# A change to a kernel

A Trainium2 kernel in Tile. Each change is traced through the code before it is run; then its result is given, and at the end why.

## The inputs

From the reference program:

~~~python
D_MODEL = 1024
BATCH = 1
SEQ = 1024
DEPTH = 2
ROPE_THETA = 10000.0
NORM_EPS = 1e-6
QBLK = 128
NEG = -1e30
A_HEADS = 6
A_HEAD_DIM = 64
A_CONFIGS = ((128, 1), (512, 4), (2048, 16))
B_HEADS = 6
B_NOPE = 64
B_ROPE = 32
B_V = 64
B_Q_LORA = 384
B_KV_LORA = 128
C_HEADS = 4
C_QK = 32
C_V = 2 * C_QK
C_SUBLN_EPS = 1e-5
A_WIDTH = A_HEADS * A_HEAD_DIM
B_WIDTH = B_HEADS * B_V
C_WIDTH = C_HEADS * C_V
MIX_WIDTH = A_WIDTH + B_WIDTH + C_WIDTH
IN_SPLITS = (A_WIDTH, A_WIDTH, A_WIDTH,
             B_Q_LORA, B_KV_LORA, B_ROPE,
             C_HEADS * 2 * C_QK, C_HEADS * 2 * C_QK, C_WIDTH)
IN_COLS = int(sum(IN_SPLITS))
D_FF = 4 * D_MODEL
kernel_name = "hybrid_dilated_mla_diffattn_block"
_drawn_inputs = setup_inputs
def setup_inputs(seed: int = 0) -> dict:
    key = jax.random.key(seed)
    ks = jax.random.split(key, 16)
    def nrm(k, shape, fan):
        return jax.random.normal(k, shape, jnp.float32) * (fan ** -0.5)
    def gain(k, shape):
        return 1.0 + 0.02 * jax.random.normal(k, shape, jnp.float32)
    return {
        "x": jax.random.normal(ks[0], (BATCH, SEQ, D_MODEL), jnp.float32),
        "ln1_g": gain(ks[1], (DEPTH, D_MODEL)),
        "w_in": nrm(ks[2], (DEPTH, D_MODEL, IN_COLS), D_MODEL),
        "mla_q_norm_g": gain(ks[3], (DEPTH, B_Q_LORA)),
        "mla_w_uq": nrm(ks[4], (DEPTH, B_Q_LORA, B_HEADS * (B_NOPE + B_ROPE)), B_Q_LORA),
        "mla_kv_norm_g": gain(ks[5], (DEPTH, B_KV_LORA)),
        "mla_w_ukv": nrm(ks[6], (DEPTH, B_KV_LORA, B_HEADS * (B_NOPE + B_V)), B_KV_LORA),
        "diff_lambda": 0.1 * jax.random.normal(ks[7], (DEPTH, 4, C_QK), jnp.float32),
        "diff_subln_g": gain(ks[8], (DEPTH, C_V)),
        "w_o": nrm(ks[9], (DEPTH, MIX_WIDTH, D_MODEL), MIX_WIDTH),
        "ln2_g": gain(ks[10], (DEPTH, D_MODEL)),
        "w_up": nrm(ks[11], (DEPTH, D_MODEL, D_FF), D_MODEL),
        "w_down": nrm(ks[12], (DEPTH, D_FF, D_MODEL), D_FF),
        "final_g": gain(ks[13], (D_MODEL,)),
    }
def setup_inputs(seed=0):
    import zlib
    import numpy as np
    out = dict(_drawn_inputs(seed))
    spreads = {}
    factors = {'ln1_g': 3.273,
     'mla_q_norm_g': 8.0,
     'mla_kv_norm_g': 8.0,
     'diff_subln_g': 5.413,
     'final_g': 2.725}
    for name, (base, spread) in spreads.items():
        noise = np.random.default_rng([zlib.crc32(name.encode()), seed]).standard_normal(out[name].shape)
        drawn = base * np.exp(spread * noise) if base else spread * noise
        out[name] = jnp.asarray(drawn.astype(out[name].dtype))
    for name, factor in factors.items():
        out[name] = (out[name] * factor).astype(out[name].dtype)
    return out
~~~

## The kernel

This version passes the check below. Parts that the changes do not touch are left out, as marked.

~~~python
import math
from contextlib import ExitStack
import numpy as np
import concourse.bass as bass
import concourse.tile as tile
from concourse import mybir
from concourse._compat import with_exitstack
F32 = mybir.dt.float32
F32R = mybir.dt.float32r
I32 = mybir.dt.int32
AF = mybir.ActivationFunctionType
ALU = mybir.AluOpType
AX = mybir.AxisListType
P = 128
S = 1024
D = 1024
NT = 8
DEPTH = 2
DFF = 4096
QA, KA, VA, CQ, CKV, KR, QC, KC, VC = 0, 384, 768, 1152, 1536, 1664, 1696, 1952, 2208
SC_A = 64 ** -0.5
SC_B = 96 ** -0.5
# ... lines 23 to 32 stand in the diff
    ctx: ExitStack,
    tc: tile.TileContext,
    x, ln1_g, w_in, q_norm_g, w_uq, kv_norm_g, w_ukv, diff_lambda, subln_g,
    w_o, ln2_g, w_up, w_down, final_g,
    c_ident, c_ropea, c_ropeb, c_maska, c_maskc,
    out,
):
# ... lines 40 to 44 left out
    dram = ctx.enter_context(tc.tile_pool(name="dram", bufs=1, space=bass.MemoryType.DRAM))
    def tl(tag, shape, name, dt=F32):
        assert 4 * math.prod(shape[1:]) <= SLOTS[tag][0]
        return pool.tile(shape, dt, tag=tag, bufs=SLOTS[tag][1], name=name)
    def b4(shape, name, dt=F32):
        return tl("big", shape, name, dt)
    def bank(tag, name):
        return psum.tile([P, 512], F32, tag=tag, bufs=BANKS[tag], name=name)
# ... lines 53 to 62 stand in the diff
        return sm.tile(shape, F32, tag=name, bufs=bufs, name=name)
    def hi_pool(o, i, scale=1.0):
        if isinstance(scale, float):
            nc.gpsimd.tensor_scalar(o, i, scale, 0.0, ALU.mult, ALU.add)
        else:
            nc.gpsimd.tensor_scalar(o, i, scale, 1.0, ALU.mult, ALU.mult)
    def hi_act(o, i, scale=1.0):
        nc.scalar.activation(o, i, AF.Copy, scale=scale)
    def lo_dve(o, i, h, scale=None):
        if scale is None:
            nc.vector.tensor_tensor(out=o, in0=i, in1=h.bitcast(F32), op=ALU.subtract)
        else:
            nc.vector.scalar_tensor_tensor(o, i, scale, h.bitcast(F32), ALU.mult, ALU.subtract)
    def lo_pool(o, i, h):
        nc.gpsimd.tensor_tensor(out=o, in0=i, in1=h.bitcast(F32), op=ALU.subtract)
    def evac(dst, src, on_act, scale=None):
        if on_act:
            nc.scalar.activation(dst, src, AF.Copy, scale=1.0 if scale is None else scale)
        elif scale is None:
            nc.vector.tensor_copy(dst, src)
        else:
            nc.vector.tensor_scalar(dst, src, scale, None, ALU.mult)
    def mm(o, a, b, start, stop):
        nc.tensor.matmul(o, a, b, start=start, stop=stop, skip_group_check=True)
    def mm3(o, ah, al, bh, bl, start, stop):
        mm(o, ah, bh, start, False)
        mm(o, ah, bl, False, False)
        mm(o, al, bh, False, stop)
    def bcast_row(ap, n):
        return ap.rearrange("(o n) -> o n", o=1).broadcast_to([P, n])
    def cols(src, n, name, bufs=2):
        t = one([P, n], name, bufs)
        nc.sync.dma_start(t, src.rearrange("(k p) -> p k", p=P))
        return t
# ... lines 97 to 102 stand in the diff
        nc.vector.tensor_scalar(v, ssq, 1.0 / n, eps, ALU.mult, ALU.add)
        ai = a.bitcast(I32)
        nc.vector.tensor_single_scalar(ai, v.bitcast(I32), 1, ALU.logical_shift_right)
        nc.vector.tensor_scalar(y.bitcast(I32), ai, -1, 0x5F3759DF, ALU.mult, ALU.add)
        for _ in range(3):
            nc.vector.tensor_tensor(out=a, in0=y, in1=y, op=ALU.mult)
            nc.vector.tensor_tensor(out=a, in0=a, in1=v, op=ALU.mult)
            nc.vector.tensor_scalar(a, a, -0.5, 1.5, ALU.mult, ALU.add)
            nc.vector.tensor_tensor(out=y, in0=y, in1=a, op=ALU.mult)
    def rope(t3, u, cos, s1, s2, h):
        nc.vector.tensor_tensor(out=u[..., 0:h], in0=t3[..., h:], in1=s1, op=ALU.mult)
        nc.vector.tensor_tensor(out=u[..., h:], in0=t3[..., 0:h], in1=s2, op=ALU.mult)
# ... lines 115 to 132 stand in the diff
        lam_init = 0.8 - 0.6 * math.exp(-0.3 * L)
        ss1 = one([P, 8], "ss1")
        hh, hl = [], []
        for t in range(NT):
            if xs is None:
                xt = b4([P, D], f"x_{L}_{t}")
                nc.sync.dma_start(xt, x[0, t * P:(t + 1) * P, :])
# ... lines 140 to 148 stand in the diff
                    nc.tensor.transpose(pt[:, d * P:(d + 1) * P], xt[:, (4 * q + d) * P:(4 * q + d + 1) * P], ident)
                av = a[:, 4 * q:4 * q + 4, :].rearrange("p a b -> p (a b)")
                bv = b[:, 4 * q:4 * q + 4, :].rearrange("p a b -> p (a b)")
# ... lines 152 to 255 stand in the diff
                for j in range(4):
                    nc.tensor.transpose(pt[:, j * P:(j + 1) * P], src(4 * q + j), ident)
                evac(dst[:, q * 512:(q + 1) * 512], pt, on_act[q])
        def make_v(vsrc, par, nm):
            v = tl("stk", [P, NT, P], f"vhl_{nm}", F32R)
            vh = v[:, :, 64 * par:64 * par + 64]
            vl = v[:, :, 64 - 64 * par:128 - 64 * par]
            hi_pool(vh, vsrc)
# ... lines 264 to 277 stand in the diff
                        n = max(256, m)
# ... lines 279 to 285 stand in the diff
                    nc.scalar.activation(p, p, AF.Exp, bias=mx, scale=-1.0, accum_out=tot)
                    if prev is None:
                        if coef is None:
                            nc.vector.reciprocal(w[:, 3:4], tot)
                            nc.gpsimd.tensor_scalar(p, p, w[:, 3:4], 1.0, ALU.mult, ALU.mult)
                        prev = p
                    else:
                        nc.vector.reciprocal(w[:, 3:4], tot)
                        nc.vector.scalar_tensor_tensor(w[:, 4:5], w[:, 3:4], hd["tot"][0][:, i], coef, ALU.mult, ALU.mult)
                        nc.vector.scalar_tensor_tensor(prev, p, w[:, 4:5], prev, ALU.mult, ALU.add)
                Ps.append(prev)
# ... lines 297 to 340 stand in the diff
            qs = tl("stk", [P, S], f"qs_{nm}", F32R)
            transp(qs, lambda t: q2[:, t, :].bitcast(F32), f"q{nm}")
            k1s = tl("stk", [P, S], f"k1s_{nm}", F32R)
# ... lines 344 to 366 stand in the diff
            qb = [b4([P, 4, 2, 96], f"qb_{nm}_{z}") for z in range(2)]
            kb = [b4([P, 4, 2, 96], f"kb_{nm}_{z}") for z in range(2)]
            vb = b4([P, NT, P], f"vb_{nm}")
            for z in range(2):
                for j in range(2):
                    hi_pool(kb[z][:, :, j, 64:96], krt[:, 4 * z:4 * z + 4, :])
            for t in range(NT):
                a = lath[t // 2][:, t % 2]
# ... lines 375 to 381 stand in the diff
                evac(qb[z][:, tz].rearrange("p a b -> p (a b)"), pq[:, 0:192], True, rq)
                kv = pq[:, 256:512].rearrange("p (h d) -> p h d", h=2)
                evac(kb[z][:, tz, :, 0:64], kv[:, :, 0:64], False, rk)
                evac(vb[:, t, :].rearrange("p (h d) -> p h d", h=2), kv[:, :, 64:128], t % 2, rk)
            for z in range(2):
                u = tl("ms", [P, 4, 2, 32], f"rpq_{nm}_{z}")
                ts_ = slice(4 * z, 4 * z + 4)
                bc = lambda w, a, b: ropeb[:, w, ts_, a:b].unsqueeze(2).broadcast_to([P, 4, 2, b - a])
                rope(qb[z][:, :, :, 64:96], u, bc(0, 0, 32), bc(1, 0, 16), bc(1, 16, 32), 16)
            return qb, kb, vb
        def prep_b(h):
# ... lines 393 to 395 left out
            hs = []
            for src, w in ((qb, "q"), (kb, "k")):
                h_ = tl("stk", [P, S], f"{w}h_{nm}", F32R)
                l_ = tl("stk", [P, S], f"{w}l_{nm}", F32R)
                for q in range(2):
                    pt = bank("x", f"pt{w}_{nm}_{q}")
                    for z in range(4):
                        nc.tensor.transpose(pt[:96, z * P:(z + 1) * P], src[q][:, z, j, :], ident)
                    cs = slice(q * 512, (q + 1) * 512)
                    hi_act(h_[:96, cs], pt[:96, :])
# ... lines 406 to 412 stand in the diff
            dl = st(f"dl_{L}")
            dlt = one([P, 4, 32], "dlt", 1)
            nc.sync.dma_start(dlt.rearrange("p a b -> p (a b)"), bcast_row(diff_lambda[L].rearrange("a b -> (a b)"), 128))
            dlp = one([P, 2, 32], "dlp", 1)
# ... lines 417 to 421 left out
            nlam = one([P, 1], "nlam")
            nc.vector.tensor_scalar(nlam, dl[:, 4:5], -lam_init, None, ALU.add)
            sg = one([P, 1], "sg")
            for j in range(2):
                nc.sync.dma_start(sg[64 * j:64 * j + 64, :], subln_g[L].rearrange("(p o) -> p o", o=1))
            sg2 = one([P, 1], "sg2")
            nc.vector.tensor_scalar(sg2, sg, 1.0 - lam_init, None, ALU.mult)
# ... lines 429 to 434 stand in the diff
            if par == 0:
                cst[i] = one([P, NT, 2, 2], "tot")
            tot = cst[i]
            maps = []
# ... lines 439 to 445 stand in the diff
                    lo_ix = (2, 3) if w == "q" else (1, 3)
                    for z in hi_ix:
                        hi_pool(r4[:, :, z, :], s2)
                    lo_pool(r4[:, :, lo_ix[0], :], s2, r4[:, :, 0, :])
                    hi_pool(r4[:, :, lo_ix[1], :], r4[:, :, lo_ix[0], :].bitcast(F32))
                    d = tl("stk", [P, S], f"{w}s_{nm}{m}", F32R)
                    transp(d, lambda t: r4[:, t].rearrange("p a b -> p (a b)").bitcast(F32), f"{w}t{nm}{m}")
                    sts_.append(d)
                maps.append(([(sts_[0], sts_[1])], cst["nlam"]))
            def fin(g, o):
                o_sum(g, o, 6 + i, par, nm)
                if par == 0:
                    return
                of = mix_tile(6 + i)[:, g * 512:(g + 1) * 512]
                pt = bank("x", f"ct_{nm}_{g}")
                for t in range(4):
                    nc.tensor.transpose(pt[:, t * P:(t + 1) * P], of[:, t * P:(t + 1) * P], ident)
                sq = tl("ms", [P, 8, 64], f"csq_{nm}_{g}")
                nc.scalar.activation(sq.rearrange("p a b -> p (a b)"), pt, AF.Square)
                r = st(f"cr_{nm}_{g}")
                nc.vector.tensor_reduce(out=r[:, 0:8], in_=sq, axis=AX.X, op=ALU.add)
                ri = st(f"ci_{nm}_{g}")[:, 0:8]
                nc.vector.reciprocal(ri.rearrange("p (a b) -> p a b", b=2), tot[:, 4 * g:4 * g + 4, 0, :])
                nc.vector.tensor_tensor(out=r[:, 0:8], in0=r[:, 0:8], in1=ri, op=ALU.mult)
                nc.vector.tensor_tensor(out=r[:, 0:8], in0=r[:, 0:8], in1=ri, op=ALU.mult)
                rstd_of(r[:, 8:16], r[:, 0:8], 64, 1e-5, 8, f"c{nm}{g}")
                nc.vector.tensor_tensor(out=r[:, 8:16], in0=r[:, 8:16], in1=ri, op=ALU.mult)
                nc.vector.tensor_tensor(out=sq, in0=pt.rearrange("p (a b) -> p a b", b=64),
                                        in1=r[:, 8:16].unsqueeze(2).broadcast_to([P, 8, 64]), op=ALU.mult)
                pb = bank("x", f"cb_{nm}_{g}")
# ... lines 476 to 499 stand in the diff
            xt = b4([P, D], f"xr_{L}_{t}")
            src = x[0] if L == 0 else x_dram
            nc.sync.dma_start(xt, src[t * P:(t + 1) * P, :])
            xs.append(xt)
        g2 = cols(ln2_g[L], 8, "g2")
# ... lines 505 to 522 stand in the diff
                for c in range(2):
# ... lines 524 to 537 stand in the diff
                    pt = su(f"ptu_{L}_{tp}_{dp}")
                    for d in range(2):
                        for j in range(2):
                            nc.tensor.transpose(pt[:, (2 * d + j) * P:(2 * d + j + 1) * P],
                                                xs[2 * tp + j][:, (2 * dp + d) * P:(2 * dp + d + 1) * P], ident)
                    for d in range(2):
                        dd = 2 * dp + d
                        hi_act(uh[dd][:, cs], pt[:, d * 256:(d + 1) * 256], g2[:, dd:dd + 1])
                        lo_dve(ul[dd][:, cs], pt[:, d * 256:(d + 1) * 256], uh[dd][:, cs], g2[:, dd:dd + 1])
                for j in range(2):
                    sumsq(ss2[:, 2 * tp + j:2 * tp + j + 1], xs[2 * tp + j], f"u{L}{tp}{j}")
        r2 = one([P, 8], "r2")
        v2 = one([P, 8], "v2")
# ... lines 551 to 558 stand in the diff
                    ah, al = res[f]
# ... lines 560 to 567 stand in the diff
                    nc.scalar.activation(r, r, AF.Square)
                    hi_pool(ah[:, cs], r)
# ... lines 570 to 584 stand in the diff
            an = up(c + 1) if c < 15 else None
            down(c, a)
            a = an
    gf = b4([P, D], "gf")
    nc.sync.dma_start(gf, bcast_row(final_g, D))
    for t in range(NT):
        sq = st(f"fsq_{t}")
        sumsq(sq[:, 0:1], xs[t], f"f{t}")
        rstd_of(sq[:, 1:2], sq[:, 0:1], D, 1e-6, 1, f"fin{t}")
        y = b4([P, D], f"y_{t}")
# ... lines 595 to 599 left out
def _constants():
    def tables(dim):
        half = dim // 2
        e = (np.arange(half, dtype=np.float32) / np.float32(half)).astype(np.float64)
        inv = (np.float32(1.0) / np.power(10000.0, e).astype(np.float32)).astype(np.float32)
        ang = (np.arange(S, dtype=np.float32)[:, None] * inv[None, :]).astype(np.float64)
        c, s = np.cos(ang), np.sin(ang)
        return np.stack([np.concatenate([c, c], 1), np.concatenate([-s, s], 1)]).astype(np.float32)
    q = np.arange(P)[:, None, None]
    b = np.arange(NT)[None, :, None]
    k = np.arange(P)[None, None, :]
    dist = (NT - 1 - b) * P + q - k
    mult = (dist <= 128).astype(np.int64) + ((dist % 4 == 0) & (dist <= 512)) + (dist % 16 == 0)
    mult = np.where(dist >= 0, mult, 0)
# ... lines 614 to 620 stand in the diff
    import concourse.tile as _tile
    from concourse import mybir as _mybir
# ... lines 623 to 625 left out
    given = [(n, _np.ascontiguousarray(inputs[n])) for n in _INS]
    given += [(f"const{i}", c) for i, c in enumerate(_constants())]
    for name, a in given:
        arrays[f"in_{name}_dram"] = a
        args.append(nc.dram_tensor(f"in_{name}_dram", a.shape, _mybir.dt.from_np(a.dtype), kind="ExternalInput").ap())
    for i, (shape, dtype) in enumerate(_OUTS):
        dt = _mybir.dt.from_np(_np.dtype(dtype))
        args.append(nc.dram_tensor(f"out_{i}_dram", shape, dt, kind="ExternalOutput").ap())
# ... lines 634 to 638 left out
~~~

## The check

Each version is built for the chip and then run in the instruction-level simulator with its race detector on. The run must end, and the outputs must be finite and agree with the reference within bounds. A version can fail by a data race, a semaphore race, a deadlock, NaN or inf, wrong values, a read of memory that it has not written, or a refusal by the build. The simulator fills memory that was never written with NaN and refuses most reads of bytes that still belong to an earlier tile. Tile gives a tile its slot at its first write; tiles of one tag take their slots in the order in which the code first writes them, while other ready work may be reordered; a deadlock over slots is found when the kernel is built. The race detector takes semaphore waits and drains, with what follows from them, as order. Queue order serves between TensorE's matmuls and transposes, except in the row-tile case below; on another engine it does not order a compute instruction's write after an earlier compute instruction's read, whatever the distance. It also counts as data races, when nothing orders them, two engines on one PSUM bank and 32-partition quadrant, reads included; two matmuls from different row tiles of one tiling mode into one bank and quadrant; and two Pool instructions in which different Q7 cores both read or both write the same 16 partitions, the cores being counted from each operand's start partition. A wait on an engine's compute instruction covers its earlier compute instructions. Most reads of SBUF or PSUM bytes last written under another tensor's name are refused, padding included.

## Change 1, to the kernel above

~~~diff
--- before.py
+++ after.py
@@ -23,10 +23,10 @@
 SC_C = 32 ** -0.5
 BIG = 3.0e38
 SLOTS = {
-    "big": (4096, 24), "stk": (4096, 10), "p4": (4096, 8),
-    "p2": (2048, 6), "pp": (2048, 6), "oo": (2048, 2), "ms": (2048, 2),
+    "ht": (4096, 8), "hs": (4096, 2), "big": (4096, 11), "w": (2048, 16), "p2": (2048, 3),
+    "pw": (4096, 5), "stk": (4096, 9), "pp": (2048, 6), "oo": (2048, 2), "ms": (2048, 2),
 }
-BANKS = {"s": 3, "pt": 2, "x": 2, "o": 1}
+BANKS = {"s": 3, "pt": 2, "x": 1, "o": 1, "f": 1}
 TC_ARGS = dict(schedule_with_timeline_sim=True)
 @with_exitstack
 def tile_trunk(
@@ -53,10 +53,13 @@
     turn = [0, 0]
     def su(name):
         turn[0] += 1
-        return bank(("pt", "x")[turn[0] % 2], name)
+        return bank(("pt", "x", "pt")[turn[0] % 3], name)
     def ss(name):
         turn[1] += 1
-        return bank(("s", "s", "s", "o")[turn[1] % 4], name)
+        return bank(("s", "s", "s", "o", "f")[turn[1] % 5], name)
+    def sx(name):
+        turn[0] += 1
+        return bank(("x", "f")[turn[0] % 2], name)
     def st(name, n=16):
         return sm.tile([P, 16], F32, tag="st", name=name)
     def one(shape, name, bufs=2):
@@ -97,6 +100,9 @@
     ident = cp.tile([P, P], F32, name="ident")
     nc.sync.dma_start(ident, c_ident)
     x_dram = dram.tile([S, D], F32, name="x_dram")
+    hl_dram = dram.tile([DEPTH * NT, P, D], F32, name="hl_dram")
+    cq_dram = dram.tile([DEPTH * S, 512], F32, name="cq_dram")
+    mix_dram = dram.tile([DEPTH * D, S], F32, name="mix_dram")
     def rstd_of(y, ssq, n, eps, w, nm):
         v = st(f"v_{nm}")[:, :w]
         a = st(f"a_{nm}")[:, :w]
@@ -115,18 +121,16 @@
         nc.vector.tensor_tensor(out=t3, in0=t3, in1=cos, op=ALU.mult)
         nc.vector.tensor_tensor(out=t3, in0=t3, in1=u, op=ALU.add)
     def sumsq(acc, src, nm, n=D):
-        junk = tl("p4" if n > 512 else "ms", [P, n], f"jk_{nm}")
+        junk = tl("pw" if n > 512 else "ms", [P, n], f"jk_{nm}")
         nc.scalar.activation(junk, src, AF.Square, accum_out=acc)
-    def split(tag, src, shape, nm, scale=None, raw_tag="p2"):
-        h = tl(tag, shape, f"h_{nm}", F32R)
-        l = tl(tag, shape, f"l_{nm}", F32R)
-        m = shape[1] // 2
-        for z in range(2):
-            cs = slice(z * m, (z + 1) * m)
-            raw = tl(raw_tag, [P, m] + shape[2:], f"r_{nm}_{z}")
-            nc.sync.dma_start(raw, src[:, cs])
-            hi_pool(h[:, cs], raw, 1.0 if scale is None else scale)
-            lo_dve(l[:, cs], raw, h[:, cs], scale)
+    def split(src, nm, scale=None, shape=None):
+        shape = shape or [P, 512]
+        h = tl("w", shape, f"h_{nm}", F32R)
+        l = tl("w", shape, f"l_{nm}", F32R)
+        raw = tl("p2", shape, f"r_{nm}")
+        nc.sync.dma_start(raw, src)
+        hi_pool(h, raw, 1.0 if scale is None else scale)
+        lo_dve(l, raw, h, scale)
         return h, l
     xs = None
     for L in range(DEPTH):
@@ -140,9 +144,8 @@
             else:
                 xt = xs[t]
                 nc.sync.dma_start(x_dram[t * P:(t + 1) * P, :], xt)
-            tg = "stk" if t < 5 else "p4"
-            a = tl(tg, [P, 8, P], f"hh_{L}_{t}", F32R)
-            b = tl(tg, [P, 8, P], f"hl_{L}_{t}", F32R)
+            a = tl("ht", [P, 8, P], f"hh_{L}_{t}", F32R)
+            b = tl("stk", [P, 8, P], f"hl_{L}_{t}", F32R)
             for q in range(2):
                 pt = su(f"ptx_{L}_{t}_{q}")
                 for d in range(4):
@@ -152,104 +155,122 @@
                 hi_act(av, pt)
                 lo_dve(bv, pt, av)
             sumsq(ss1[:, t:t + 1], xt, f"x{L}{t}")
+            nc.sync.dma_start(hl_dram[L * NT + t].rearrange("p (a b) -> p a b", a=8), b.bitcast(F32))
             hh.append(a)
             hl.append(b)
         xs = None
         r1 = one([P, 8], "r1")
         g1 = cols(ln1_g[L], 8, "g1")
         rstd_of(r1, ss1, D, 1e-6, 8, f"n1{L}")
-        qa = [b4([P, NT, P], f"qa_{L}_{i}") for i in range(3)]
-        ka = [b4([P, NT, P], f"ka_{L}_{i}") for i in range(3)]
-        va = [b4([P, NT, P], f"va_{L}_{i}") for i in range(3)]
-        qc = [b4([P, NT, P], f"qc_{L}_{i}") for i in range(2)]
-        kc = [b4([P, NT, P], f"kc_{L}_{i}") for i in range(2)]
-        vc = [b4([P, NT, P], f"vc_{L}_{i}") for i in range(2)]
+        heads = {}
         krt = one([P, NT, 32], "krt", 1)
-        cqb = [b4([P, 2, 512], f"cqb_{L}_{t}") for t in range(4)]
-        def evac_heads(dst, ps, t, n):
-            for i in range(n):
-                evac(dst[i][:, t, :], ps[:, i * P:(i + 1) * P], i % 2 == 0, r1[:, t:t + 1])
+        ropeb = one([P, 2, NT, 32], "ropeb", 1)
+        nc.sync.dma_start(ropeb, c_ropeb.rearrange("c (t p) d -> p c t d", p=P))
+        maskc = one([P, 512], "maskc", 1)
+        nc.sync.dma_start(maskc, c_maskc)
         ropea = b4([P, 2, NT, 64], f"ropea_{L}")
         nc.sync.dma_start(ropea, c_ropea.rearrange("c (t p) d -> p c t d", p=P))
-        ropeb = b4([P, 2, NT, 32], f"ropeb_{L}")
-        nc.sync.dma_start(ropeb, c_ropeb.rearrange("c (t p) d -> p c t d", p=P))
         maska = b4([P, S], f"maska_{L}")
         nc.sync.dma_start(maska, c_maska)
-        maskc = b4([P, S], f"maskc_{L}")
-        nc.sync.dma_start(maskc, c_maskc)
-        def rope_heads(tiles, tab, nh, hd, nm):
-            for i, src in enumerate(tiles):
-                for t2 in range(4):
-                    u = tl("oo", [P, 2, nh, hd], f"ru_{L}_{nm}_{i}_{t2}")
-                    ts_ = slice(2 * t2, 2 * t2 + 2)
-                    t3 = src[:, ts_, :].rearrange("p t (h d) -> p t h d", h=nh)
-                    bc = lambda z, a, b: tab[:, z, ts_, a:b].unsqueeze(2).broadcast_to([P, 2, nh, b - a])
-                    h = hd // 2
-                    rope(t3, u, bc(0, 0, hd), bc(1, 0, h), bc(1, h, hd), h)
+        def rope_heads(src, t2, tab, nh, hd, nm):
+            u = tl("oo", [P, 2, nh, hd], f"ru_{L}_{nm}_{t2}")
+            ts_ = slice(2 * t2, 2 * t2 + 2)
+            t3 = src[:, ts_, :].rearrange("p t (h d) -> p t h d", h=nh)
+            bc = lambda z, a, b: tab[:, z, ts_, a:b].unsqueeze(2).broadcast_to([P, 2, nh, b - a])
+            h = hd // 2
+            rope(t3, u, bc(0, 0, hd), bc(1, 0, h), bc(1, h, hd), h)
+        def evac_token(ci, outs, ps, t):
+            for j, dst in enumerate(outs):
+                w = dst.shape[-1]
+                evac(dst[:, t, :], ps[:, j * P:j * P + w], j % 2 == 0, r1[:, t:t + 1])
+            if t % 2:
+                tab, nh, hd = (ropea, 2, 64) if ci[0] == "A" else (ropeb, 4, 32)
+                for j in range(2):
+                    rope_heads(outs[j], t // 2, tab, nh, hd, f"{ci}{j}")
+        def pieces(ci):
+            i = int(ci[1])
+            if ci[0] == "A":
+                cols_ = [QA + i * P, KA + i * P, VA + i * P]
+            else:
+                cols_ = [QC + i * P, KC + i * P, VC + i * P]
+            heads[ci] = [b4([P, NT, P], f"{w}_{L}_{ci}") for w in "qkv"]
+            return cols_, heads[ci]
+        def load_cols(raw, k, cols_):
+            for j, c0 in enumerate(cols_):
+                w = 32 if c0 == KR else P
+                nc.sync.dma_start(raw[:, j * P:j * P + w], w_in[L, k * P:(k + 1) * P, c0:c0 + w])
+        cols_, outs = pieces("C0")
+        cols_, outs = cols_ + [KR], outs + [krt]
+        pts = [bank(tg, f"pj_{L}_{z}")[:, :416] for z, tg in enumerate(("s", "pt", "x", "s", "pt", "s", "o", "f"))]
+        for k in range(8):
+            raw = tl("pp", [P, 416], f"wr_{L}_{k}")
+            load_cols(raw, k, cols_)
+            wh = tl("pp", [P, 416], f"wh_{L}_{k}", F32R)
+            wl = tl("pp", [P, 416], f"wl_{L}_{k}", F32R)
+            hi_pool(wh, raw, g1[:, k:k + 1])
+            lo_dve(wl, raw, wh, g1[:, k:k + 1])
+            for t in range(NT):
+                mm3(pts[t], hh[t][:, k, :], hl[t][:, k, :], wh, wl, k == 0, k == 7)
+        for t in range(NT):
+            evac_token("C0", outs, pts[t], t)
+        def filler():
+            for ci, bp in (("A0", 3), ("C1", 0), ("A1", 1), ("A2", 2)):
+                ws = []
+                cols_, outs = pieces(ci)
+                cols_ = cols_ + [CQ + bp * P]
+                cq = b4([P, NT, P], f"cq_{L}_{bp}")
+                outs = outs + [cq]
+                for k in range(8):
+                    raw = tl("p2", [P, 512], f"wr_{L}_{ci}_{k}")
+                    load_cols(raw, k, cols_)
+                    wh = tl("w", [P, 512], f"wh_{L}_{ci}_{k}", F32R)
+                    wl = tl("w", [P, 512], f"wl_{L}_{ci}_{k}", F32R)
+                    hi_pool(wh, raw, g1[:, k:k + 1])
+                    lo_dve(wl, raw, wh, g1[:, k:k + 1])
+                    ws.append((wh, wl))
+                for t in range(NT):
+                    hlt = tl("hs", [P, 8, P], f"hs_{L}_{ci}_{t}", F32R)
+                    nc.sync.dma_start(hlt.bitcast(F32), hl_dram[L * NT + t].rearrange("p (a b) -> p a b", a=8))
+                    ps = bank("f", f"pf_{L}_{ci}_{t}")
+                    for k in range(8):
+                        mm3(ps, hh[t][:, k, :], hlt[:, k, :], ws[k][0], ws[k][1], k == 0, k == 7)
+                    evac_token(ci, outs, ps, t)
+                    if t == NT - 1:
+                        nc.sync.dma_start(cq_dram[L * S:(L + 1) * S, bp * P:(bp + 1) * P].rearrange("(t p) c -> p t c", p=P), cq)
+                    yield
+        fill = filler()
         ssl = one([P, 16], "ssl")
         rl = one([P, 16], "rl")
-        def lat_stats():
-            for t in range(NT):
-                cc = cqb[t // 2][:, t % 2, :]
-                sumsq(ssl[:, t:t + 1], cc[:, 0:384], f"cq{L}{t}", 384)
-                sumsq(ssl[:, 8 + t:9 + t], cc[:, 384:512], f"ck{L}{t}", 128)
-            rstd_of(rl[:, 0:8], ssl[:, 0:8], 384, 1e-6, 8, f"lq{L}")
-            rstd_of(rl[:, 8:16], ssl[:, 8:16], 128, 1e-6, 8, f"lk{L}")
-            u = tl("oo", [P, NT, 32], f"rkr_{L}")
-            rope(krt, u, ropeb[:, 0], ropeb[:, 1, :, 0:16], ropeb[:, 1, :, 16:32], 16)
-        after = {
-            1: lambda: rope_heads(qa, ropea, 2, 64, "qa"),
-            2: lambda: rope_heads(ka, ropea, 2, 64, "ka"),
-            4: lambda: rope_heads(qc, ropeb, 4, 32, "qc"),
-            5: lambda: rope_heads(kc, ropeb, 4, 32, "kc"),
-        }
-        chunks = [(QA, 384), (KA, 384), (VA, 384), (CKV, 416), (KC, 512), (CQ, 384)]
-        for ci, (c0, cw) in enumerate(chunks):
-            pts = [bank(tg, f"pj_{L}_{ci}_{z}")[:, :cw] for z, tg in enumerate(("s", "pt", "x", "s", "pt", "x", "s", "o"))]
-            for k in range(8):
-                raw = tl("p2", [P, cw], f"wr_{L}_{ci}_{k}")
-                nc.sync.dma_start(raw, w_in[L, k * P:(k + 1) * P, c0:c0 + cw])
-                wh = tl("pp", [P, cw], f"wh_{L}_{ci}_{k}", F32R)
-                wl = tl("pp", [P, cw], f"wl_{L}_{ci}_{k}", F32R)
-                hi_pool(wh, raw, g1[:, k:k + 1])
-                lo_dve(wl, raw, wh, g1[:, k:k + 1])
-                for t in range(NT):
-                    mm3(pts[t], hh[t][:, k, :], hl[t][:, k, :], wh, wl, k == 0, k == 7)
-                if k == 3 and ci in after:
-                    after[ci]()
-            for t in range(NT):
-                ps = pts[t]
-                rt = r1[:, t:t + 1]
-                if ci < 3:
-                    evac_heads((qa, ka, va)[ci], ps, t, 3)
-                elif ci == 5:
-                    evac(cqb[t // 2][:, t % 2, 0:384], ps, t % 2, rt)
-                elif ci == 3:
-                    evac(cqb[t // 2][:, t % 2, 384:512], ps[:, 0:128], True, rt)
-                    evac(krt[:, t, :], ps[:, 128:160], False, rt)
-                    evac_heads(qc, ps[:, 160:416], t, 2)
-                else:
-                    evac_heads(kc, ps[:, 0:256], t, 2)
-                    evac_heads(vc, ps[:, 256:512], t, 2)
         mixf = {}
         def mix_tile(f):
             if f not in mixf:
                 mixf[f] = b4([P, S], f"mix_{L}_{f}")
             return mixf[f]
+        def mix_out(f, g):
+            cs = slice(g * 512, (g + 1) * 512)
+            nc.sync.dma_start(mix_dram[L * D + f * P:L * D + (f + 1) * P, cs], mixf[f][:, cs])
         lath, latl = [], []
-        def lat_transposed():
-            for t in range(NT):
-                cc = cqb[t // 2][:, t % 2, :]
-                pt = bank("x", f"ptl_{L}_{t}")
+        def latents(half):
+            for t in range(4 * half, 4 * half + 4):
+                cc = tl("p2", [P, 512], f"cc_{L}_{t}")
+                nc.sync.dma_start(cc, cq_dram[L * S + t * P:L * S + (t + 1) * P, :])
+                sumsq(ssl[:, t:t + 1], cc[:, 0:384], f"cq{L}{t}", 384)
+                sumsq(ssl[:, 8 + t:9 + t], cc[:, 384:512], f"ck{L}{t}", 128)
+                pt = sx(f"ptl_{L}_{t}")
                 for d in range(4):
                     nc.tensor.transpose(pt[:, d * P:(d + 1) * P], cc[:, d * P:(d + 1) * P], ident)
                 if t % 2 == 0:
-                    lath.append(b4([P, 2, 4, P], f"lath_{L}_{t}", F32R))
-                    latl.append(b4([P, 2, 4, P], f"latl_{L}_{t}", F32R))
+                    lath.append(tl("ht", [P, 2, 4, P], f"lath_{L}_{t}", F32R))
+                    latl.append(tl("ht", [P, 2, 4, P], f"latl_{L}_{t}", F32R))
                 a = lath[t // 2][:, t % 2].rearrange("p a b -> p (a b)")
                 b = latl[t // 2][:, t % 2].rearrange("p a b -> p (a b)")
                 hi_act(a, pt)
                 lo_dve(b, pt, a)
+            if half:
+                rstd_of(rl[:, 0:8], ssl[:, 0:8], 384, 1e-6, 8, f"lq{L}")
+                rstd_of(rl[:, 8:16], ssl[:, 8:16], 128, 1e-6, 8, f"lk{L}")
+                u = tl("oo", [P, NT, 32], f"rkr_{L}")
+                rope(krt, u, ropeb[:, 0], ropeb[:, 1, :, 0:16], ropeb[:, 1, :, 16:32], 16)
         def transp(dst, src, nm, on_act=(True, True)):
             for q in range(2):
                 pt = bank("x", f"pt_{nm}_{q}")
@@ -264,14 +285,14 @@
             lo_pool(vl, vsrc, vh)
             return v, 64 * par, 64 - 64 * par
         def scores(hd, g):
-            maps, mask, scale, nm = hd["maps"], hd["mask"], hd["scale"], hd["nm"]
+            maps, scale, nm = hd["maps"], hd["scale"], hd["nm"]
             Ps = []
-            for i in range(4 * g, 4 * g + 4):
+            for i in range(2 * g, 2 * g + 2):
                 W = (i + 1) * P
                 prev = None
                 for mi, (passes, coef) in enumerate(maps):
                     w = st(f"w_{nm}_{i}_{mi}")
-                    p = tl("p2" if W <= 512 else "p4", [P, W], f"p_{nm}_{i}_{mi}")
+                    p = tl("pw", [P, W], f"p_{nm}_{i}_{mi}")
                     for c0 in range(0, W, 512):
                         s = bank("s", f"s_{nm}_{i}_{mi}_{c0}")
                         m = min(512, W - c0)
@@ -279,7 +300,7 @@
                         for pi, (lq, rk) in enumerate(passes):
                             mm(s[:, 0:n], lq[:, i * P:(i + 1) * P], rk[:, c0:c0 + n], pi == 0, pi == len(passes) - 1)
                         z = c0 // 512
-                        nc.vector.tensor_tensor_reduce(out=p[:, c0:c0 + m], in0=s[:, 0:m], in1=mask[:, S - W + c0:S - W + c0 + m], scale=-scale,
+                        nc.vector.tensor_tensor_reduce(out=p[:, c0:c0 + m], in0=s[:, 0:m], in1=hd["mask"](W, c0, m), scale=-scale,
                                                        scalar=w[:, 0:1] if z else BIG, op0=ALU.add, op1=ALU.min, accum_out=w[:, z:z + 1])
                     mx = w[:, (W - 1) // 512:(W - 1) // 512 + 1]
                     tot = hd["tot"][mi][:, i] if "tot" in hd else w[:, 2:3]
@@ -297,44 +318,60 @@
             return Ps
         def values(hd, g, Ps):
             (v, oh, ol), nm = hd["v"], hd["nm"]
-            o = bank("o", f"o_{nm}_{g}")
-            nk = 4 * g + 4
-            for j in range(nk):
-                i0 = max(4 * g, j)
-                off = (i0 - 4 * g) * P
-                pt = bank("pt", f"ptp_{nm}_{g}_{j}")
-                for i in range(i0, 4 * g + 4):
-                    nc.tensor.transpose(pt[:, (i - 4 * g) * P:(i - 4 * g + 1) * P], Ps[i - 4 * g][:, j * P:(j + 1) * P], ident)
-                ph = tl("pp", [P, 512], f"ph_{nm}_{g}_{j}", F32R)
-                pl = tl("pp", [P, 512], f"pl_{nm}_{g}_{j}", F32R)
-                hi_act(ph[:, off:], pt[:, off:])
-                lo_dve(pl[:, off:], pt[:, off:], ph[:, off:])
-                last = j == nk - 1
-                if 512 - off >= 256:
-                    mm(o[:, off:], v[:, j, :], ph[:, off:], j == 0, False)
-                    mm(o[:, off:], v[:, j, :], pl[:, off:], False, last)
-                else:
-                    mm(o[0:64, off:], v[:, j, oh:oh + 64], ph[:, off:], False, False)
-                    mm(o[0:64, off:], v[:, j, oh:oh + 64], pl[:, off:], False, False)
-                    mm(o[0:64, off:], v[:, j, ol:ol + 64], ph[:, off:], False, last)
-            hd["fin"](g, o)
+            if g % 2 == 0:
+                hd["o"] = bank("o", f"o_{nm}_{g}")
+            o, b0 = hd["o"], g % 2 * 256
+            for jp in range(g + 1):
+                n = 512 if jp < g else 384
+                pt = bank("pt", f"ptp_{nm}_{g}_{jp}")
+                for c in range(n // P):
+                    qi, j = (c % 2, 2 * jp + c // 2) if c < 2 or jp < g else (1, 2 * jp + 1)
+                    nc.tensor.transpose(pt[:, c * P:(c + 1) * P], Ps[qi][:, j * P:(j + 1) * P], ident)
+                ph = tl("pp", [P, 512], f"ph_{nm}_{g}_{jp}", F32R)
+                pl = tl("pp", [P, 512], f"pl_{nm}_{g}_{jp}", F32R)
+                hi_act(ph[:, :n], pt[:, :n])
+                lo_dve(pl[:, :n], pt[:, :n], ph[:, :n])
+                for c in range(2):
+                    j = 2 * jp + c
+                    if c == 0 or jp < g:
+                        cs = slice(c * 256, c * 256 + 256)
+                        mm(o[:, b0:b0 + 256], v[:, j, :], ph[:, cs], g % 2 == 0 and j == 0, False)
+                        mm(o[:, b0:b0 + 256], v[:, j, :], pl[:, cs], False, False)
+                    else:
+                        cs, os_ = slice(256, 384), slice(b0 + 128, b0 + 256)
+                        mm(o[0:64, os_], v[:, j, oh:oh + 64], ph[:, cs], False, False)
+                        mm(o[0:64, os_], v[:, j, oh:oh + 64], pl[:, cs], False, False)
+                        mm(o[0:64, os_], v[:, j, ol:ol + 64], ph[:, cs], False, g % 2 == 1)
+            if g % 2 == 1:
+                hd["fin"](g // 2, o)
         def o_sum(g, o, f, par, nm):
             tmp = tl("oo", [P, 512], f"ot_{nm}_{g}")
             nc.scalar.activation(tmp[0:64, :], o[64:128, :], AF.Copy)
             dst = mix_tile(f)[64 * par:64 * par + 64, g * 512:(g + 1) * 512]
             nc.vector.tensor_tensor(out=dst, in0=o[0:64, :], in1=tmp[0:64, :], op=ALU.add)
         def fin_mix(f, par, nm):
-            return lambda g, o: o_sum(g, o, f, par, nm)
+            def fin(g, o):
+                o_sum(g, o, f, par, nm)
+                if par and f not in (4, 5):
+                    mix_out(f, g)
+            return fin
+        def mask_a(W, c0, m):
+            return maska[:, S - W + c0:S - W + c0 + m]
+        def mask_c(W, c0, m):
+            if c0 + m == W:
+                return maskc[:, 512 - m:512]
+            return maskc[:, 0:1].broadcast_to([P, m])
         def prep_a(h):
             i, par = h // 2, h % 2
+            qa, ka, va = heads[f"A{i}"]
             nm = f"A{L}{h}"
             c = slice(64 * par, 64 * par + 64)
             q2 = tl("stk", [P, NT, P], f"q2_{nm}", F32R)
-            hi_pool(q2[:, :, 0:64], qa[i][:, :, c])
-            lo_dve(q2[:, :, 64:128], qa[i][:, :, c], q2[:, :, 0:64])
+            hi_pool(q2[:, :, 0:64], qa[:, :, c])
+            lo_dve(q2[:, :, 64:128], qa[:, :, c], q2[:, :, 0:64])
             k2 = [tl("stk", [P, 4, 192], f"k2_{nm}_{z}", F32R) for z in range(2)]
             for z in range(2):
-                src = ka[i][:, 4 * z:4 * z + 4, c]
+                src = ka[:, 4 * z:4 * z + 4, c]
                 hi_pool(k2[z][:, :, 0:64], src)
                 lo_dve(k2[z][:, :, 64:128], src, k2[z][:, :, 0:64])
                 hi_pool(k2[z][:, :, 128:192], src)
@@ -344,23 +381,23 @@
             transp(k1s, lambda t: k2[t // 4][:, t % 4, 0:128].bitcast(F32), f"k1{nm}")
             k2s = tl("stk", [P, S], f"k2s_{nm}", F32R)
             transp(k2s, lambda t: k2[t // 4][:, t % 4, 64:192].bitcast(F32), f"k2{nm}", (True, False))
-            return dict(maps=[([(qs, k1s), (qs, k2s)], None)], mask=maska, scale=SC_A, nm=nm,
-                        v=make_v(va[i][:, :, c], par, nm), fin=fin_mix(i, par, nm))
+            return dict(maps=[([(qs, k1s), (qs, k2s)], None)], mask=mask_a, scale=SC_A, nm=nm,
+                        v=make_v(va[:, :, c], par, nm), fin=fin_mix(i, par, nm))
         pair = {}
         def pair_b(i):
             nm = f"B{L}{i}"
             gq = cols(q_norm_g[L], 3, "gq")
             gk = cols(kv_norm_g[L], 1, "gk")
             wqr = [tl("ms", [P, 192], f"wqr_{nm}_{k}") for k in range(3)]
-            wqh = tl("stk", [P, 3, 192], f"wqh_{nm}", F32R)
-            wql = tl("stk", [P, 3, 192], f"wql_{nm}", F32R)
+            wqh = tl("hs", [P, 3, 192], f"wqh_{nm}", F32R)
+            wql = tl("hs", [P, 3, 192], f"wql_{nm}", F32R)
             for k in range(3):
                 nc.sync.dma_start(wqr[k], w_uq[L, k * P:(k + 1) * P, i * 192:(i + 1) * 192])
                 hi_pool(wqh[:, k], wqr[k], gq[:, k:k + 1])
                 lo_dve(wql[:, k], wqr[k], wqh[:, k], gq[:, k:k + 1])
             wkr = tl("ms", [P, 256], f"wkr_{nm}")
             nc.sync.dma_start(wkr, w_ukv[L, :, i * 256:(i + 1) * 256])
-            wk = tl("stk", [P, 2, 256], f"wk_{nm}", F32R)
+            wk = tl("w", [P, 2, 256], f"wk_{nm}", F32R)
             wkh, wkl = wk[:, 0], wk[:, 1]
             hi_pool(wkh, wkr, gk)
             lo_dve(wkl, wkr, wkh, gk)
@@ -375,7 +412,7 @@
                 b = latl[t // 2][:, t % 2]
                 rq, rk = rl[:, t:t + 1], rl[:, 8 + t:9 + t]
                 z, tz = t // 4, t % 4
-                pq = bank("x", f"pq_{nm}_{t}")
+                pq = sx(f"pq_{nm}_{t}")
                 for k in range(3):
                     mm3(pq[:, 0:192], a[:, k, :], b[:, k, :], wqh[:, k, :], wql[:, k, :], k == 0, k == 2)
                 mm3(pq[:, 256:512], a[:, 3, :], b[:, 3, :], wkh, wkl, False, True)
@@ -406,7 +443,7 @@
                     lo_dve(l_[:96, cs], pt[:96, :], h_[:96, cs])
                 hs += [h_[:96], l_[:96]]
             qh, ql, kh, kl = hs
-            return dict(maps=[([(qh, kh), (qh, kl), (ql, kh)], None)], mask=maskc, scale=SC_B, nm=nm,
+            return dict(maps=[([(qh, kh), (qh, kl), (ql, kh)], None)], mask=mask_c, scale=SC_B, nm=nm,
                         v=make_v(vb[:, :, 64 * j:64 * j + 64], j, nm), fin=fin_mix(3 + i, j, nm))
         cst = {}
         def prep_c0():
@@ -429,6 +466,7 @@
             cst["nlam"], cst["sg2"] = nlam, sg2
         def prep_c(h):
             i, par = h // 2, h % 2
+            qc, kc, vc = heads[f"C{i}"]
             nm = f"C{L}{h}"
             if h == 0:
                 prep_c0()
@@ -439,7 +477,7 @@
             for m in range(2):
                 c = slice(64 * par + 32 * m, 64 * par + 32 * m + 32)
                 sts_ = []
-                for w, src in (("q", qc[i]), ("k", kc[i])):
+                for w, src in (("q", qc), ("k", kc)):
                     r4 = tl("stk", [P, NT, 4, 32], f"{w}4_{nm}{m}", F32R)
                     s2 = src[:, :, c]
                     hi_ix = (0, 1) if w == "q" else (0, 2)
@@ -476,24 +514,29 @@
                 for t in range(4):
                     nc.tensor.transpose(pb[:, t * P:(t + 1) * P], sq[:, 2 * t:2 * t + 2, :].rearrange("p a b -> p (a b)"), ident)
                 hi_act(of, pb)
-            return dict(tot=[tot[:, :, m, par:par + 1] for m in range(2)], maps=maps, mask=maskc, scale=SC_C, nm=nm, v=make_v(vc[i][:, :, 64 * par:64 * par + 64], par, nm), fin=fin)
-        units = [(prep_a, h) for h in range(6)] + [(prep_c, h) for h in range(4)] + [(prep_b, h) for h in range(6)]
-        extra = {4: lat_stats, 7: lat_transposed, 8: lambda: pair.update({0: pair_b(0)}),
-                 10: lambda: pair.update({1: pair_b(1)}), 12: lambda: pair.update({2: pair_b(2)})}
+                mix_out(6 + i, g)
+            return dict(tot=[tot[:, :, m, par:par + 1] for m in range(2)], maps=maps, mask=mask_c, scale=SC_C, nm=nm, v=make_v(vc[:, :, 64 * par:64 * par + 64], par, nm), fin=fin)
+        units = [(prep_c, 0), (prep_c, 1), (prep_a, 0), (prep_a, 1), (prep_c, 2), (prep_c, 3)]
+        units += [(prep_a, h) for h in range(2, 6)] + [(prep_b, h) for h in range(6)]
+        extra = {(8, 0): lambda: latents(0), (8, 1): lambda: latents(1), (8, 3): lambda: pair.update({0: pair_b(0)}),
+                 (10, 1): lambda: pair.update({1: pair_b(1)}), (12, 1): lambda: pair.update({2: pair_b(2)})}
         hds = [None] * len(units)
         hds[0] = units[0][0](units[0][1])
+        next(fill, None)
+        next(fill, None)
         pend = None
         for n in range(len(units)):
-            for g in range(2):
+            for g in range(4):
                 Ps = scores(hds[n], g)
-                if g == 1 and n + 1 < len(units):
+                if g == 2 and n + 1 < len(units):
                     f, h = units[n + 1]
                     hds[n + 1] = f(h)
                 if pend is not None:
                     values(*pend)
                 pend = (hds[n], g, Ps)
-            if n in extra:
-                extra[n]()
+                next(fill, None)
+                if (n, g) in extra:
+                    extra[(n, g)]()
         values(*pend)
         xs = []
         for t in range(NT):
@@ -505,18 +548,23 @@
         ss2 = one([P, 8], "ss2")
         uh = [None] * 8
         ul = [None] * 8
-        groups = [(0, 1), (2, 6), (7, 3), (4, 5)]
+        groups = [(6, 0), (7, 1), (2, 3), (4, 5)]
         for gi, fs in enumerate(groups):
             ws, mx = [], []
             for f in fs:
                 sc = cst["sg2"] if f >= 6 else None
-                ws.append(split("p4", w_o[L, f * P:(f + 1) * P, :].rearrange("p (z n) -> p z n", z=2), [P, 2, 512], f"wo_{L}_{f}", sc))
+                ws.append([split(w_o[L, f * P:(f + 1) * P, z * 512:(z + 1) * 512], f"wo_{L}_{f}_{z}", sc) for z in range(2)])
                 mh = tl("stk", [P, S], f"mixh_{L}_{f}", F32R)
                 ml = tl("stk", [P, S], f"mixl_{L}_{f}", F32R)
                 for z in range(2):
                     cs = slice(z * 512, (z + 1) * 512)
-                    hi_pool(mh[:, cs], mixf[f][:, cs])
-                    lo_dve(ml[:, cs], mixf[f][:, cs], mh[:, cs])
+                    if f in (4, 5):
+                        raw = mixf[f][:, cs]
+                    else:
+                        raw = tl("pp", [P, 512], f"mixr_{L}_{f}_{z}")
+                        nc.sync.dma_start(raw, mix_dram[L * D + f * P:L * D + (f + 1) * P, cs])
+                    hi_pool(mh[:, cs], raw)
+                    lo_dve(ml[:, cs], raw, mh[:, cs])
                 mx.append((mh, ml))
             for t in range(NT):
                 ts_ = slice(t * P, (t + 1) * P)
@@ -524,14 +572,14 @@
                     o = ss(f"po_{L}_{gi}_{t}_{c}")
                     cs = slice(c * 512, (c + 1) * 512)
                     for fi in range(2):
-                        mm3(o, mx[fi][0][:, ts_], mx[fi][1][:, ts_], ws[fi][0][:, c], ws[fi][1][:, c], fi == 0, fi == 1)
+                        mm3(o, mx[fi][0][:, ts_], mx[fi][1][:, ts_], ws[fi][c][0], ws[fi][c][1], fi == 0, fi == 1)
                     nc.vector.tensor_tensor(out=xs[t][:, cs], in0=o, in1=xs[t][:, cs], op=ALU.add)
                 if gi < len(groups) - 1 or t % 2 == 0:
                     continue
                 if t == 1:
                     for d in range(8):
-                        uh[d] = b4([P, S], f"uh_{L}_{d}", F32R)
-                        ul[d] = b4([P, S], f"ul_{L}_{d}", F32R)
+                        uh[d] = tl("ht", [P, S], f"uh_{L}_{d}", F32R)
+                        ul[d] = tl(("big", "big", "big", "hs", "hs", "pw", "pw", "pw")[d], [P, S], f"ul_{L}_{d}", F32R)
                 tp = t // 2
                 cs = slice(tp * 256, (tp + 1) * 256)
                 for dp in range(4):
@@ -551,8 +599,8 @@
         nc.vector.tensor_scalar(v2, ss2, 1.0 / D, 1e-6, ALU.mult, ALU.add)
         nc.vector.reciprocal(r2, v2)
         def up(c):
-            ws = [split("p4", w_up[L, z * 512:(z + 1) * 512, c * 256:(c + 1) * 256].rearrange("(k p) n -> p k n", p=P),
-                        [P, 4, 256], f"wu_{L}_{c}_{z}") for z in range(2)]
+            ws = [split(w_up[L, z * 256:(z + 1) * 256, c * 256:(c + 1) * 256].rearrange("(k p) n -> p k n", p=P),
+                        f"wu_{L}_{c}_{z}", None, [P, 2, 256]) for z in range(4)]
             res = [(tl("stk", [P, S], f"ah_{L}_{c}_{f}", F32R), tl("stk", [P, S], f"al_{L}_{c}_{f}", F32R)) for f in range(2)]
             for z in range(2):
                 for f in range(2):
@@ -560,8 +608,8 @@
                     cs = slice(z * 512, (z + 1) * 512)
                     o = su(f"pu_{L}_{c}_{f}_{z}")
                     for k in range(8):
-                        wh = ws[k // 4][0][:, k % 4, f * P:(f + 1) * P]
-                        wl = ws[k // 4][1][:, k % 4, f * P:(f + 1) * P]
+                        wh = ws[k // 2][0][:, k % 2, f * P:(f + 1) * P]
+                        wl = ws[k // 2][1][:, k % 2, f * P:(f + 1) * P]
                         mm3(o, wh, wl, uh[k][:, cs], ul[k][:, cs], k == 0, k == 7)
                     r = tl("pp", [P, 512], f"r_{L}_{c}_{f}_{z}")
                     nc.scalar.activation(r, o, AF.Relu)
@@ -570,15 +618,15 @@
                     lo_dve(al[:, cs], r, ah[:, cs])
             return res
         def down(c, a):
-            ws = [split("p4", w_down[L, (2 * c + f) * P:(2 * c + f + 1) * P, :].rearrange("p (z n) -> p z n", z=2),
-                        [P, 2, 512], f"wd_{L}_{c}_{f}") for f in range(2)]
+            ws = [[split(w_down[L, (2 * c + f) * P:(2 * c + f + 1) * P, z * 512:(z + 1) * 512], f"wd_{L}_{c}_{f}_{z}")
+                   for z in range(2)] for f in range(2)]
             for t in range(NT):
                 ts_ = slice(t * P, (t + 1) * P)
                 for z in range(2):
                     o = ss(f"pd_{L}_{c}_{t}_{z}")
                     cs = slice(z * 512, (z + 1) * 512)
                     for f in range(2):
-                        mm3(o, a[f][0][:, ts_], a[f][1][:, ts_], ws[f][0][:, z], ws[f][1][:, z], f == 0, f == 1)
+                        mm3(o, a[f][0][:, ts_], a[f][1][:, ts_], ws[f][z][0], ws[f][z][1], f == 0, f == 1)
                     nc.vector.scalar_tensor_tensor(xs[t][:, cs], o, r2[:, t:t + 1], xs[t][:, cs], ALU.mult, ALU.add)
         a = up(0)
         for c in range(16):
@@ -614,7 +662,7 @@
     ma = np.where(mult > 0, np.log(np.maximum(mult, 1)) / SC_A, -1e30)
     mc = np.where(dist >= 0, 0.0, -1e30)
     return [np.eye(P, dtype=np.float32), tables(64), tables(32),
-            ma.reshape(P, S).astype(np.float32), mc.reshape(P, S).astype(np.float32)]
+            ma.reshape(P, S).astype(np.float32), np.ascontiguousarray(mc.reshape(P, S)[:, 512:]).astype(np.float32)]
 def kernel(**inputs):
     import numpy as _np
     import concourse.bacc as _bacc
~~~

### Trace

1. The hunks, in the diff's order.
- `SLOTS`/`BANKS`: new tags `ht`, `hs`, `w`, `pw`. `big` 24 to 11, `stk` 10 to 9, `p2` 6 to 3. `x` 2 to 1, new bank `f`.
- `su`, `ss`, new `sx`: bank rotations.
- New DRAM tiles `hl_dram`, `cq_dram`, `mix_dram`.
- `sumsq`, `split`: tags, and one raw per call.
- Layer head: `hh` in `ht`; `hl` in `stk`, stored to DRAM.
- Projection: only C0 and `krt` up front, the rest by the generator `filler`.
- `mix_out`, `latents`, `scores` in four groups of two rows, `values` in key pairs, `mask_a`/`mask_c`.
- `prep_*`, `pair_b`: sources and tags. Unit order and `extra`.
- Tail: mixes reloaded, `uh`/`ul` over four tags, 2 KiB weights.
- Constant: the last 512 columns of the C mask.

2. Space. Old slots: 98304+40960+32768+12288+12288+4096+4096 = 204800 bytes. New: 32768+8192+45056+32768+6144+20480+36864+12288+4096+4096 = 202752. `ropeb` and `maskc` add 2048 each, giving 206848, a net growth of 2048. The visible small tiles (ident, krt, dlt, dlp, tot, gains) add about 3.6 KiB, so about 210.4 KB of about 212,800 before tag `st`, whose count is in left-out lines. The total cannot be closed; it is a residual risk. Banks: 3+2+1+1+1 = 8.

3. Shapes against slots. `wqh` [P,3,192] is 2304 in `hs` 4096; `wk` [P,2,256] is 2048 in `w`; lath is 4096 in `ht`; `cc` is 2048 in `p2`. The first projection uses s,pt,x,s,pt,s,o,f: 3 s, 2 pt, one each of x, o and f. All eight fit.

4. Is each head group projected before its prep? There are 2 calls of `next(fill)`, then one per (n,g). A0's eighth yield comes after (1,1), and `prep_a(0)` runs at (1,2). C1 needs 16: 2+12+2 precede (3,2). A1: 24 before (5,2). A2: 32 before (7,2). `latents(0)` at (8,0) follows all four `cq_dram` writes. Blocks bp 3,0,1,2 cover columns 0 to 511, CQ+384 being CKV = 1536. No c0 there equals KR = 1664, so the 32-wide case is C0's alone. Closed.

5. `big`, 11 slots. ropea, maska, C0's 3, A0's 4 and mix_6 make 10 at (0,2). C0's tiles end with `prep_c(1)`. At (1,2): ropea, maska, A0's 3, mix_6, C1's 4 = 10. (3,2) and (5,2) are also 10. At (10,1) two pairs are 5+5, maska and mix_2 being done; (12,1) is also 10 after mix_3 is stored. Tail: 8 `xr` plus mix_4 and mix_5 is 10; those two are last read before group 3's t loop, then `ul` takes 3, giving 11. It fits exactly.

6. `pw`, 5 slots. In a C unit pend holds 2, the current rows 2, the second map's `p` 1: exactly 5, and `p` frees after the combine. In the tail, `ul` takes 3 and junk rotates in 2. `ht`: `hh` is last read at (7,1), then 4+4 lath/latl, then 8 `uh`. `hs`: hlt, then wqh/wql, then two `ul`. `w`: 16 per filler block, 8 per `up` and per `down`. Closed.

7. `stk`, 9 slots, C to C at (0,2) and (4,2). Old unit 5 (four strips and v); new qs0, ks0, qs1, r4, ks1 make 10. So the first `evac` into ks1 waits, holding the single `x` bank. Can a strip of unit n still be freed? That needs `scores(n,3)`, which takes `s`, `pw` and `st`. Its `pw` slots come from `values(n,1)`, which needs pt, pp and o. Unit n has par 0, so its `fin` does `o_sum` and `return`: no `x`, no `st`. The filler step there uses f and hs. Nothing in that chain waits on ks1, and ready work may be reordered. No cycle.

8. C to A at (1,2) and (5,2) is sharper. Here par is 1, so `fin` in `values(n,1)` takes bank `x` and an `st` tile before `scores(n,3)` takes its own `st`. If k2s waited for a slot while holding `x`, the cycle would close. Count: 5 old, k2_0, k2_1, qs, k1s = 9. But `transp` for k2s reads k2_0 only in q = 0 (`k2[t // 4]`, t 0 to 3), and those transposes precede the `evac`. k2_0 is then released and k2s takes its slot; v follows k2_1. Earlier, q2 is released by the qs transposes before k1s. No wait on scores arises.

9. B to B: 5+4 is 9, and v is a tenth. It waits on `scores(n,3)` holding no bank, and B's `fin` takes no `st` or `x`. A to C: 4+3+r4+d = 9. A to B: 4+5 = 9. Up/down: 4+4. Closed.

10. `values` numerics. g = 1: jp 0 has n 512, with (0,0),(1,0),(0,1),(1,1); jp 1 has n 384, with (0,2),(1,2),(1,3). Row 0 against key 3 is masked, so omitting it is right. g = 3 ends at (1,7). Start is set only for even g at j = 0, clearing the bank's bits; by the Trainium skill's PSUM page, columns 256 to 511 then overwrite on the first write without it. `o` lives across g 0/1, `fin` gets g//2, and no other `o` user intervenes. The 64-row writes stay in column quadrants 0 and 1 with contraction 128, so there is no row tile change.

11. `mask_c`. Last chunk: the old start S-W+c0 equals S-m, now 512-m. Otherwise W ≥ 640, and old columns end at 1536-W ≤ 896, all zero; the new column 0 is old column 512 (b = 4), also zero. Equal.

12. DRAM round trips. `hl_dram` stores `b.bitcast(F32)` and loads into `hlt.bitcast(F32)`: no dtype change, so HWDGE is legal under the Trainium skill's DMA page. Values are already rounded bits. Whether the builder insists on a compute producer for a float32r matmul operand is not shown. mix_6 and mix_7 are stored after `hi_act(of, pb)`; mixes 0 to 3 are stored when par is 1, both row halves present. Mixes 4 and 5 stay in SBUF and are read there. Each load overlaps a traced write to a pool tile, so Tile orders it.

13. `latents`: ssl columns 0-3 and 8-11, then 4-7 and 12-15, with `rstd_of` only under `if half`; pair_b(0) is at (8,3). `pq` keeps its first start at k = 0, clearing the bank for columns 256 up. Tail groups cover 6,0,7,1,2,3,4,5, with the sg2 scale for f ≥ 6. `up` has four weight pieces of two k each: k//2, k%2. Consistent.

14. Weighing. No fault is found. The riskiest new access is k2s with one `x` bank and nine `stk` slots, closed by `k2[t // 4]` releasing k2_0 before the first `evac`. Remaining risks are the C to C wait, the near-full SBUF with an unseen `st` count, and the float32r load by DMA. The forecast is a pass.

Verdict before the run: it passes the check (chance of passing: 75 in 100).

### Result

The version passed the check.

## Why change 1 passed

A near version was refused by the build:

~~~text
ValueError: only gpsimd can initiate dmas that cast (dtypes that differ, or float32r to float32r), but attempted to cast in_=AP(tensor=Tile(name='hl_0_0_79', shape=VecI64([128, 8, 128]), dtype=dt.float32r, base_partition=0, manual_sbuf_range=None, manual_base_name=None, donated_from=None), offset=0, ap=[[1024, 128], [128, 8], [1, 128]], const_val=None, runtime_checks=(), dep_tracking_offset=None) to out=AP(tensor=Tile(name='hl_dram_72', shape=VecI64([16, 128, 1024]), dtype=dt.float32r, base_partition=0, manual_sbuf_range=None, manual_base_name=None, donated_from=None), offset=0, ap=[[1024, 128], [128, 8], [1, 128]], const_val=None, runtime_checks=(), dep_tracking_offset=None)
[cut]
~~~

From that version to this one:

~~~diff
--- before.py
+++ after.py
@@ -101,5 +101,5 @@
     nc.sync.dma_start(ident, c_ident)
     x_dram = dram.tile([S, D], F32, name="x_dram")
-    hl_dram = dram.tile([DEPTH * NT, P, D], F32R, name="hl_dram")
+    hl_dram = dram.tile([DEPTH * NT, P, D], F32, name="hl_dram")
     cq_dram = dram.tile([DEPTH * S, 512], F32, name="cq_dram")
     mix_dram = dram.tile([DEPTH * D, S], F32, name="mix_dram")
@@ -156,5 +156,5 @@
                 lo_dve(bv, pt, av)
             sumsq(ss1[:, t:t + 1], xt, f"x{L}{t}")
-            nc.sync.dma_start(hl_dram[L * NT + t].rearrange("p (a b) -> p a b", a=8), b)
+            nc.sync.dma_start(hl_dram[L * NT + t].rearrange("p (a b) -> p a b", a=8), b.bitcast(F32))
             hh.append(a)
             hl.append(b)
@@ -231,5 +231,5 @@
                 for t in range(NT):
                     hlt = tl("hs", [P, 8, P], f"hs_{L}_{ci}_{t}", F32R)
-                    nc.sync.dma_start(hlt, hl_dram[L * NT + t].rearrange("p (a b) -> p a b", a=8))
+                    nc.sync.dma_start(hlt.bitcast(F32), hl_dram[L * NT + t].rearrange("p (a b) -> p a b", a=8))
                     ps = bank("f", f"pf_{L}_{ci}_{t}")
                     for k in range(8):
~~~

The easiest break is the trip of the low halves of the transposed input through DRAM. `hl_dram` is declared `F32`. The store reads `b.bitcast(F32)` and the reload writes `hlt.bitcast(F32)`, so both DMAs from `nc.sync` have float32 on both sides and are plain copies. The matmuls then read the same bytes as `F32R`, already rounded when `lo_dve(bv, pt, av)` wrote them.

The near version declared `hl_dram` as `F32R` and passed `b` and `hlt` without the bitcast. The build stopped at the store: "only gpsimd can initiate dmas that cast (dtypes that differ, or float32r to float32r)", naming `hl_0_0_79` and `hl_dram_72`. Its reload had the same form, but the message never reached it.

The rule is in the message. The Trainium skill's page on DMA agrees: a float32r source is read as float32, a float32r destination always casts, and casting DMAs belong to GpSimd.

The order of store and reload rests on Tile, which tracks the accesses to the `hl_dram` tile. The run reported no race.

On a chip. No chip run of this version is shown, and a pass in the simulator leaves that open.

The trace in hindsight. The forecast was right. Step 12 decided it: it names both bitcasts and the rule on casts. It did not say that float32r on both sides would itself be refused, which is what the near version shows.

One step has a wrong figure. Step 2 says the small tiles "add about 3.6 KiB"; the visible shapes and buffer counts give 3320 bytes before any padding and 3584 with each slot padded to 32 bytes, which is 3.5 KiB; its "210.4 KB" stands. Its space total also rested on the left-out count of tag `st`.

The pass settles three doubts: the space fits, the build accepts `hlt`, a float32r matmul operand filled by a float32 DMA from the DRAM tile `hl_dram`, and the waits on `stk` slots with one `x` bank form no cycle that the build finds.

To carry over. When a change spills a float32r tile to DRAM and reloads it by `nc.sync`, check that both sides of each DMA are float32, by the DRAM tile's dtype and a bitcast on the SBUF side; float32r on both sides is also refused.
